# Retuned head loads, plan cost model, row-projection tail, gMLP spatial stage and four-tile conv up-projection

A Trainium2 kernel in Tile, reviewed for correctness before it was run.

## The reference

~~~python
import math
import jax, jax.numpy as jnp
from jax import lax
import numpy as np
D_MODEL = 1024
BATCH = 1
SEQ = 256
DEPTH = 2
N_MIXERS = 2
N_A_LAYERS = (DEPTH + 1) // 2
N_B_LAYERS = DEPTH // 2
GMLP_WIDTH = D_MODEL
GMLP_CHUNK = 128
GMLP_GROUPS = 8
GMLP_GROUP_DIM = GMLP_WIDTH // GMLP_GROUPS
N_HEADS = 16
HEAD_DIM = D_MODEL // N_HEADS
MOBA_BLOCK = 256
MOBA_TOPK = 3
Q_CHUNK = 128
REL_BUCKETS = 32
REL_MAX_DIST = 128
FFN_DIM = 2816
CONV_WIDTH = 3
LN_EPS = 1e-5
DN_ALPHA = (2 * DEPTH) ** 0.25
DN_BETA = (8 * DEPTH) ** -0.25
kernel_name = "hybrid_gmlp_moba_convffn_deepnorm"
def layer_norm(x, g, b):
    xf = x.astype(jnp.float32)
    mu = jnp.mean(xf, axis=-1, keepdims=True)
    var = jnp.mean(jnp.square(xf - mu), axis=-1, keepdims=True)
    y = (xf - mu) * lax.rsqrt(var + LN_EPS)
    return (y * g.astype(jnp.float32) + b.astype(jnp.float32)).astype(x.dtype)
def rel_bucket(dist):
    n = jnp.maximum(dist, 0)
    max_exact = REL_BUCKETS // 2
    nf = jnp.maximum(n, 1).astype(jnp.float32)
    large = max_exact + (jnp.log(nf / max_exact) / math.log(REL_MAX_DIST / max_exact)
                         * (REL_BUCKETS - max_exact)).astype(jnp.int32)
    large = jnp.minimum(large, REL_BUCKETS - 1)
    return jnp.where(n < max_exact, n, large)
def chunked_gmlp(x, w_in, ln_g, ln_b, w_s, b_s, w_out):
    B, S, _ = x.shape
    z = jax.nn.gelu(x @ w_in)
    u, v = jnp.split(z, 2, axis=-1)
    v = layer_norm(v, ln_g, ln_b)
    nc = S // GMLP_CHUNK
    v = v.reshape(B, nc, GMLP_CHUNK, GMLP_GROUPS, GMLP_GROUP_DIM)
    causal = jnp.tril(jnp.ones((GMLP_CHUNK, GMLP_CHUNK), dtype=bool))
    w = jnp.where(causal[None], w_s, jnp.zeros_like(w_s))
    sv = jnp.einsum('gts,bnsgc->bntgc', w, v) + b_s.T[None, None, :, :, None]
    return (u * sv.reshape(B, S, GMLP_WIDTH)) @ w_out
def moba_attention(x, w_qkv, w_o, rel_bias):
    B, S, _ = x.shape
    H, Dh, L = N_HEADS, HEAD_DIM, MOBA_BLOCK
    nb = -(-S // L)
    sp = nb * L
    nq = S // Q_CHUNK
    topk = min(MOBA_TOPK, nb)
    qkv = (x @ w_qkv).reshape(B, S, 3, H, Dh)
    q = jnp.transpose(qkv[:, :, 0], (0, 2, 1, 3)) * (Dh ** -0.5)
    pad = ((0, 0), (0, 0), (0, sp - S), (0, 0))
    k = jnp.pad(jnp.transpose(qkv[:, :, 1], (0, 2, 1, 3)), pad)
    v = jnp.pad(jnp.transpose(qkv[:, :, 2], (0, 2, 1, 3)), pad)
    kb = k.reshape(B, H, nb, L, Dh)
    vb = v.reshape(B, H, nb, L, Dh)
    kbar = jnp.mean(kb.astype(jnp.float32), axis=3).astype(k.dtype)
    bias_hb = rel_bias.T
    qc = jnp.moveaxis(q.reshape(B, H, nq, Q_CHUNK, Dh), 2, 0)
    bi = jnp.arange(B)[:, None, None, None]
    hi = jnp.arange(H)[None, :, None, None]
    hi5 = hi[..., None]
    blk = jnp.arange(nb)
    off = jnp.arange(L)
    def chunk_fn(args):
        c, q_c = args
        t = c * Q_CHUNK + jnp.arange(Q_CHUNK)
        cur = (c * Q_CHUNK) // L
        gate = jnp.einsum('bhqd,bhnd->bhqn', q_c, kbar).astype(jnp.float32)
        gate = jnp.where(blk < cur, gate, -jnp.inf)
        _, idx = lax.top_k(gate, topk)
        sel_ok = idx < cur
        k_sel = kb[bi, hi, idx]
        v_sel = vb[bi, hi, idx]
        k_own = lax.dynamic_index_in_dim(kb, cur, axis=2, keepdims=False)
        v_own = lax.dynamic_index_in_dim(vb, cur, axis=2, keepdims=False)
        s_sel = jnp.einsum('bhqd,bhqjld->bhqjl', q_c, k_sel).astype(jnp.float32)
        s_own = jnp.einsum('bhqd,bhld->bhql', q_c, k_own).astype(jnp.float32)
        d_sel = t[None, None, :, None, None] - (idx[..., None] * L + off)
        d_own = t[:, None] - (cur * L + off)[None, :]
        s_sel = s_sel + bias_hb[hi5, rel_bucket(d_sel)].astype(jnp.float32)
        s_own = s_own + bias_hb[:, rel_bucket(d_own)][None].astype(jnp.float32)
        s_sel = jnp.where(sel_ok[..., None], s_sel, -jnp.inf)
        s_own = jnp.where(d_own >= 0, s_own, -jnp.inf)
        logits = jnp.concatenate([s_sel.reshape(B, H, Q_CHUNK, topk * L), s_own], axis=-1)
        p = jax.nn.softmax(logits, axis=-1)
        p_sel = p[..., :topk * L].reshape(B, H, Q_CHUNK, topk, L).astype(v.dtype)
        p_own = p[..., topk * L:].astype(v.dtype)
        return (jnp.einsum('bhqjl,bhqjld->bhqd', p_sel, v_sel)
                + jnp.einsum('bhql,bhld->bhqd', p_own, v_own))
    o = lax.map(chunk_fn, (jnp.arange(nq, dtype=jnp.int32), qc))
    o = jnp.transpose(o, (1, 0, 3, 2, 4)).reshape(B, S, H * Dh)
    return o @ w_o
def conv_ffn(x, w_up, conv_w, conv_b, w_down):
    S = x.shape[1]
    h = x @ w_up
    hp = jnp.pad(h, ((0, 0), (CONV_WIDTH - 1, 0), (0, 0)))
    hc = conv_b
    for j in range(CONV_WIDTH):
        hc = hc + conv_w[j] * hp[:, j:j + S]
    g, val = jnp.split(hc, 2, axis=-1)
    return (jax.nn.gelu(g) * val) @ w_down
def setup_inputs(seed: int = 0) -> dict:
    key = jax.random.key(seed)
    ks = jax.random.split(key, 20)
    f32 = jnp.float32
    D = D_MODEL
    def nrm(k, shape, scale):
        return jax.random.normal(k, shape, f32) * scale
    return {
        "x": nrm(ks[0], (BATCH, SEQ, D), 1.0),
        "ln_mix_g": 1.0 + nrm(ks[1], (DEPTH, D), 0.01),
        "ln_mix_b": nrm(ks[2], (DEPTH, D), 0.01),
        "ln_ffn_g": 1.0 + nrm(ks[3], (DEPTH, D), 0.01),
        "ln_ffn_b": nrm(ks[4], (DEPTH, D), 0.01),
        "a_w_in": nrm(ks[5], (N_A_LAYERS, D, 2 * GMLP_WIDTH), D ** -0.5),
        "a_ln_g": 1.0 + nrm(ks[6], (N_A_LAYERS, GMLP_WIDTH), 0.01),
        "a_ln_b": nrm(ks[7], (N_A_LAYERS, GMLP_WIDTH), 0.01),
        "a_w_s": nrm(ks[8], (N_A_LAYERS, GMLP_GROUPS, GMLP_CHUNK, GMLP_CHUNK), GMLP_CHUNK ** -0.5),
        "a_b_s": 1.0 + nrm(ks[9], (N_A_LAYERS, GMLP_GROUPS, GMLP_CHUNK), 0.01),
        "a_w_out": nrm(ks[10], (N_A_LAYERS, GMLP_WIDTH, D), GMLP_WIDTH ** -0.5 * DN_BETA),
        "b_w_qkv": nrm(ks[11], (N_B_LAYERS, D, 3 * D), D ** -0.5),
        "b_w_o": nrm(ks[12], (N_B_LAYERS, D, D), D ** -0.5 * DN_BETA),
        "rel_bias": nrm(ks[13], (REL_BUCKETS, N_HEADS), 0.5),
        "f_w_up": nrm(ks[14], (DEPTH, D, 2 * FFN_DIM), D ** -0.5),
        "f_conv_w": nrm(ks[15], (DEPTH, CONV_WIDTH, 2 * FFN_DIM), CONV_WIDTH ** -0.5),
        "f_conv_b": nrm(ks[16], (DEPTH, 2 * FFN_DIM), 0.01),
        "f_w_down": nrm(ks[17], (DEPTH, FFN_DIM, D), FFN_DIM ** -0.5 * DN_BETA),
    }
def reference(x, ln_mix_g, ln_mix_b, ln_ffn_g, ln_ffn_b, a_w_in, a_ln_g, a_ln_b, a_w_s,
              a_b_s, a_w_out, b_w_qkv, b_w_o, rel_bias, f_w_up, f_conv_w, f_conv_b,
              f_w_down):
    for i in range(DEPTH):
        j = i // N_MIXERS
        if i % N_MIXERS == 0:
            y = chunked_gmlp(x, a_w_in[j], a_ln_g[j], a_ln_b[j], a_w_s[j], a_b_s[j], a_w_out[j])
        else:
            y = moba_attention(x, b_w_qkv[j], b_w_o[j], rel_bias)
        x = layer_norm(DN_ALPHA * x + y, ln_mix_g[i], ln_mix_b[i])
        y = conv_ffn(x, f_w_up[i], f_conv_w[i], f_conv_b[i], f_w_down[i])
        x = layer_norm(DN_ALPHA * x + y, ln_ffn_g[i], ln_ffn_b[i])
    return x
_drawn_inputs = setup_inputs
def setup_inputs(seed=0):
    import zlib
    import numpy as np
    out = dict(_drawn_inputs(seed))
    spreads = {}
    factors = {'ln_mix_g': 3.69,
     'ln_mix_b': 3.668,
     'ln_ffn_g': 4.155,
     'ln_ffn_b': 11.53,
     'a_ln_g': 32.497,
     'a_ln_b': 33.491,
     'a_b_s': 23.24,
     'f_conv_b': 8.0}
    for name, (base, spread) in spreads.items():
        noise = np.random.default_rng([zlib.crc32(name.encode()), seed]).standard_normal(out[name].shape)
        drawn = base * np.exp(spread * noise) if base else spread * noise
        out[name] = __import__('jax').numpy.asarray(drawn.astype(out[name].dtype))
    for name, factor in factors.items():
        out[name] = (out[name] * factor).astype(out[name].dtype)
    return out
~~~

## The kernel before

This version passed the check below.

Parts that the change does not touch are left out, as marked.

~~~python
import math
from contextlib import ExitStack
import numpy as np
import concourse.bass as bass
import concourse.tile as tile
from concourse import mybir
from concourse._compat import with_exitstack
from concourse.masks import make_identity
F32 = mybir.dt.float32
F32R = mybir.dt.float32r
AF = mybir.ActivationFunctionType
ALU = mybir.AluOpType
PSUM = bass.MemoryType.PSUM
ENG = mybir.EngineType
P = 128
D = 1024
S = 256
DEPTH = 2
KT = D // P
FFN = 2816
FT = FFN // P
NT = S // P
HEADS = 16
DH = 64
PAIRS = HEADS // 2
GROUPS = 8
BUCKETS = 32
MAX_DIST = 128
EPS = 1e-5
ALPHA = (2 * DEPTH) ** 0.25
MASKED = -1e30
HALF = 512
CH = 2048
SUB = 1024
DIST = 384
BANKS = 8
HEAD = (("a_v", 0, 0, 256), ("xT", 0, 0, 256), ("a_v", 0, 256, 512), ("a_v", 0, 512, 1024), ("xT", 0, 256, 512), ("a_v", 0, 1024, 1536),
        ("a_v", 0, 1536, 2048), ("xT", 0, 512, 768), ("xT", 0, 768, 1024), ("a_v", 1, 0, 1024), ("a_v", 1, 1024, 2048), ("xT", 0, 1024, 1536),
        ("a_v", 2, 0, 1024), ("a_v", 2, 1024, 2048), ("xT", 0, 1536, 2048), ("a_v", 3, 0, 1024), ("a_v", 3, 1024, 2048))
CHUNKS = 5
RAWS = 2
TAIL = 6
T0_WAITS = (4600, 6000)
T1_WAITS = (2600, 3300, 4000, 4700)
REST = 25000
AHEAD = 12000
class Buf:
    def __init__(self, ap, prev=()):
        self.ap, self.prev = ap, list(prev)
        self.ops, self.wr, self.rd = [], {}, {}
class Ring:
    def __init__(self, tiles):
        self.tiles, self.held, self.n = tiles, [None] * len(tiles), 0
    def new(self):
        i = self.n % len(self.tiles)
        self.n += 1
        b = Buf(self.tiles[i], [self.held[i]] if self.held[i] else [])
        self.held[i] = b
        return b
class Op:
    __slots__ = ("i", "eng", "ns", "emit", "deps", "bufs", "fill", "due", "start", "end", "table", "nbytes", "rank")
class Plan:
    LATE = {"pe": 200.0, "act": 140.0, "dve": 130.0, "pool": 200.0, "sp": 910.0}
    def __init__(self):
        self.ops, self.line, self.due = [], 0.0, []
    def op(self, eng, ns, emit, r=(), w=(), fill=False, table=None, nbytes=0, rank=None):
        o = Op()
        o.rank = rank
        o.i, o.eng, o.ns, o.emit, o.fill, o.table, o.nbytes = len(self.ops), eng, ns, emit, fill, table, nbytes
        o.deps, o.bufs = set(), []
        for x in r:
            b, parts = x if isinstance(x, tuple) else (x, (0,))
            for p in parts:
                o.deps.add(b.wr[p])
                b.rd.setdefault(p, []).append(o)
            b.ops.append(o)
        for x in w:
            b, parts = x if isinstance(x, tuple) else (x, (0,))
            for p in parts:
                if p in b.wr:
                    o.deps.add(b.wr[p])
                o.deps.update(b.rd.pop(p, ()))
                b.wr[p] = o
            b.ops.append(o)
            o.bufs.append(b)
        o.deps.discard(o)
        self.ops.append(o)
        if eng == "pe":
            self.line += ns
        return o
    def later(self, ns, fn):
        self.due.append((self.line + ns, len(self.due), fn))
        self.due.sort(key=lambda d: d[:2])
# ... lines 94 to 96 left out
    def emit(self):
# ... lines 98 to 104 left out
        for o in ops:
            o.due = math.inf
            if o.eng == "pe":
                o.due = t
                t += o.ns
        for o in reversed(ops):
            if o.due == math.inf:
                o.due = t
            for d in o.deps:
                d.due = min(d.due, o.due - self.lag(d, o) - (d.ns + (2000.0 if d.eng == "sp" else 0.0)))
        for o in ops:
            if o.rank is not None:
                o.due = o.rank - 1e6
        succ, left = {}, {}
        for o in ops:
            left[o] = len(o.deps)
            for d in o.deps:
                succ.setdefault(d, []).append(o)
        engines = ("pe", "act", "dve", "pool", "sp")
        free = dict.fromkeys(engines, 0.0)
        cand = {e: [] for e in engines}
        bus, table = 0.0, None
        order = []
        bulk = [o for o in ops if o.eng == "pe" and not o.fill]
        nb = 0
        def ready(o):
            return max([0.0] + [d.end + self.lag(d, o) for d in o.deps])
        for o in ops:
            if not left[o]:
                cand[o.eng].append((0.0, o))
        while len(order) < len(ops):
            best = None
            for e in engines:
                c = cand[e]
                if e == "pe":
                    c = [x for x in c if x[1].fill or (nb < len(bulk) and x[1] is bulk[nb])]
                if not c:
                    continue
                s0 = min(max(free[e], r) for r, _ in c)
                now = [x for x in c if max(free[e], x[0]) <= s0 + 1.0]
                if e == "pe":
                    pick = min(now, key=lambda x: (not x[1].fill, x[1].due))
                else:
                    pick = min(now, key=lambda x: x[1].due)
                    for x in c:
                        s = max(free[e], x[0])
                        if x[1].due < pick[1].due and s0 < s < s0 + pick[1].ns and \
                                s + x[1].ns <= pick[1].due and x[1].due < s0 + pick[1].ns:
                            pick = x
                s = max(free[e], pick[0])
                if best is None or s < best[0]:
                    best = (s, e, pick)
            s, e, pick = best
            o = pick[1]
            cand[e].remove(pick)
            if o.eng == "pe" and not o.fill:
                nb += 1
            o.start = s
            if e == "sp":
                bus = max(bus, s + 1100.0) + o.nbytes / 360.0
                free[e] = max(s + 475.0, bus - 1500.0)
                o.end = bus
            else:
                extra = 0.0
                if o.table and o.table != table:
                    extra, table = 1300.0, o.table
                o.end = free[e] = s + o.ns + extra
            order.append(o)
            for x in succ.get(o, ()):
                left[x] -= 1
                if not left[x]:
                    cand[x.eng].append((ready(x), x))
        order.sort(key=lambda o: (o.start, o.i))
        for o in order:
            o.emit()
    def lag(self, d, o):
        if d.eng == o.eng:
            return 0.0 if d.eng == "pe" else 910.0 if d.eng == "sp" else 130.0
        return self.LATE[d.eng] + (150.0 if o.eng == "pe" else 0.0)
def flat(ap):
# ... lines 185 to 189 left out
def trunk_kernel(ctx: ExitStack, tc: tile.TileContext, a: dict, out: bass.AP):
    nc = tc.nc
    plan = Plan()
    sb = ctx.enter_context(tc.tile_pool(name="sb", bufs=1))
    ps = ctx.enter_context(tc.tile_pool(name="ps", bufs=1, space=PSUM))
    dram = ctx.enter_context(tc.tile_pool(name="dram", bufs=1, space=bass.MemoryType.DRAM))
    ctx.enter_context(tc.manual_schedule())
    def tiles(name, n, cols, dtype=F32):
        return [sb.tile([P, cols], dtype, name=f"{name}{i}") for i in range(n)]
    whi, wlo = Ring(tiles("whi", 2 * CHUNKS, SUB, F32R)), Ring(tiles("wlo", 2 * CHUNKS, SUB, F32R))
    raws = Ring(tiles("raw", RAWS, CH))
    xt2 = sb.tile([P, 2 * KT * S], F32R, name="xt2")
    xth, xtl = Ring([xt2[:, :KT * S]]), Ring([xt2[:, KT * S:]])
    xboth = xt2.rearrange("p (x k s) -> p x k s", x=2, k=KT)
    xs_ = tiles("x", NT, D)
    rowring = Ring(tiles("lnrow", 1, 2 * D))
    stat = Ring(tiles("stat", 4, 32))
    smax = Ring(tiles("smax", 8, 4))
    rr = sb.tile([P, 2 * FT * S], F32R, name="rr")
    ff = sb.tile([P, 6 * SUB], F32, name="ff")
    owners = {"rr": [], "ff": []}
    def place(which, at, cols):
        t = rr if which == "rr" else ff
        prev = [b for s, e, b in owners[which] if s < at + cols and at < e]
        b = Buf(t[:, at:at + cols], prev)
        owners[which] = [x for x in owners[which] if not (at <= x[0] and x[1] <= at + cols)] + [(at, at + cols, b)]
        return b
    class Places(Ring):
        def __init__(self, which, ats, cols):
            self.args = [(which, at, cols) for at in ats]
            self.n = 0
        def new(self):
            self.n += 1
            return place(*self.args[(self.n - 1) % len(self.args)])
    x32a, x32b = Places("ff", (4608, 5120), HALF), Places("ff", (5632, 5888), S)
    banks = [ps.tile([P, HALF], F32, name=f"bank{i}") for i in range(BANKS)]
    bank_of = [(i - BANKS, None, False) for i in range(BANKS)]
    state = {"age": 0, "next": 0}
    def bank(long=False):
        i = min((i for i in range(BANKS) if not bank_of[i][2]), key=lambda i: bank_of[i][0])
        old = bank_of[i][1]
        b = Buf(banks[i], [old] if old else [])
# ... lines 232 to 234 left out
    def done_with(b):
        for i in range(BANKS):
            if bank_of[i][1] is b:
                bank_of[i] = (bank_of[i][0], b, False)
    def mms(seq, r, w, fill=False, ns=None):
        for o, l, x, _, _ in seq if ns is None else ():
            n = flat(x)
            ns = (ns or 0.0) + max(107.0, n / 2.4) + 2.5 if l.dtype == F32R else (218.0 if n <= P else n / 0.6 + 5)
        def emit():
            for o, l, x, start, stop in seq:
                nc.tensor.matmul(o, l, x, start=start, stop=stop)
        plan.op("pe", ns, emit, r, w, fill)
    def transposes(seq, r, w):
        def emit():
            for o, x in seq:
                nc.tensor.transpose(o, x, ident.ap)
        plan.op("pe", 110.0 * len(seq), emit, list(r) + [ident], w, True)
    def act(o, x, func, r, w, bias=None, scale=None, accum=None, psum=False, table=None):
        kw = {k: v for k, v in (("bias", bias), ("scale", scale), ("accum_out", accum)) if v is not None}
        ns = (51 if psum else 93) + 0.833 * flat(x) + 93 * (sum(not isinstance(v, float) for v in kw.values()))
        plan.op("act", ns, lambda: nc.scalar.activation(o, x, func, **kw), r, w, table=table)
    def dve(ns, emit, r, w):
        plan.op("dve", ns, emit, r, w)
    def tt(o, x, y, op, r, w):
        dve(70 + 1.04 * flat(x), lambda: nc.vector.tensor_tensor(o, x, y, op=op), r, w)
    def stt(o, x, s, y, op0, op1, r, w):
        dve((70 if isinstance(s, float) else 130) + 1.04 * flat(x),
            lambda: nc.vector.scalar_tensor_tensor(o, x, s, y, op0=op0, op1=op1), r, w)
    def ts(o, x, s1, s2, op0, op1, r, w):
        dve(187 + 0.52 * flat(x), lambda: nc.vector.tensor_scalar(o, x, s1, s2, op0=op0, op1=op1), r, w)
    def load(o, src, w, r=(), nbytes=None, rank=None):
        nbytes = nbytes or flat(o) * P * 4
        plan.op("sp", nbytes / 360.0, lambda: nc.sync.dma_start(o, src), r, w, nbytes=nbytes, rank=rank)
    def split(hi, lo, src, psum=False, by="act"):
        (hb, hp, hv), (lb, lp, lv), (xb, xp, xv) = hi, lo, src
        if by == "dve":
            dve(70 + 0.52 * flat(xv), lambda: nc.vector.tensor_copy(hv, xv), [(xb, xp)], [(hb, hp)])
        else:
            act(hv, xv, AF.Copy, [(xb, xp)], [(hb, hp)], psum=psum)
        tt(lv, xv, hv.bitcast(F32), ALU.subtract, [(xb, xp), (hb, hp)], [(lb, lp)])
    stream = []
    stream += [("a_v", c) for c in range(4)]
    stream += [("a_u", c) for c in range(4)]
    stream += [("a_out", c) for c in range(4)]
    stream += [("f_up0", c) for c in range(FT)]
    stream += [("f_dn0", c) for c in range(FT // 2)]
    stream += [("b_v", c) for c in range(4)]
    stream += [("b_qk", c) for c in range(8)]
    stream += [("b_o", c) for c in range(4)]
    stream += [("f_up1", c) for c in range(FT)]
    stream += [("f_dn1", c) for c in range(FT // 2)]
    where = {s: i for i, s in enumerate(stream)}
    chunks = {}
    head_at, at = {}, 0
    for rank, (kind, i, s, e) in enumerate(HEAD):
        head_at[kind, i, s] = (rank, at, e - s)
        at += (e - s) * P
    def load_head(o, w, kind, i, s):
        rank, at, n = head_at[kind, i, s]
        load(o, bass.AP(tensor=a["head"].tensor, offset=a["head"].offset + at, ap=[[n, P], [1, n]]), w, rank=rank)
    xrows = [Buf(t) for t in xs_]
    def raw_of(i):
        if i == 2:
            early = place("ff", 2560, CH)
        elif i == 3:
            return [(b, b.ap, 0) for b in xrows]
        else:
            early = raws.new()
        return [(early, early.ap[:, s * SUB:(s + 1) * SUB], s * 4) for s in range(2)]
    def prep(i):
        name, c = stream[i]
        raw = raw_of(i)
        if name != "a_v":
            load(raw[0][0].ap, a[name][c], [(raw[0][0], range(8))])
        for _, _, s, e in [h for h in HEAD if h[:2] == (name, c)]:
            b, v, p0 = raw[s // SUB]
            o = s % SUB
            load_head(v[:, o:o + e - s], [(b, range(p0 + o // 256, p0 + (o + e - s) // 256))], name, c, s)
        subs = []
        for s in range(2):
            hi, lo = whi.new(), wlo.new()
            rb, rv, p0 = raw[s]
            pieces = [(0, 256), (256, 512), (512, 1024)] if not i + s else [(0, 512), (512, 1024)] if name == "a_v" or i in FINE else [(0, SUB)]
            for b, e in pieces:
                split((hi, range(b // 256, e // 256), hi.ap[:, b:e]), (lo, range(b // 256, e // 256), lo.ap[:, b:e]),
                      (rb, range(p0 + b // 256, p0 + e // 256), rv[:, b:e]))
            subs.append((hi, lo))
        chunks[i] = subs
    FINE = set()
    for n in ("f_up0", "f_up1"):
        FINE |= set(range(where[n, 0], where[n, 5]))
    def sub(name, c, s):
        return chunks[where[name, c]][s]
    def spent(name, c):
        i = where[name, c] + CHUNKS
        if i < len(stream):
            prep(i)
    def const(name, cols):
        return Buf(sb.tile([P, cols], F32, name=name))
    ident, nhalf = const("ident", P), const("nhalf", 1)
    lncol, convc = const("lncol", 6 * KT), const("convc", DEPTH * 2 * FT * 4)
    plan.op("pool", 400, lambda: make_identity(nc, ident.ap), (), [ident])
    plan.op("dve", 70, lambda: nc.vector.memset(nhalf.ap, -0.5), (), [nhalf])
    def xt_new():
        return xth.new(), xtl.new()
    def xt_view(b):
        return b.ap.rearrange("p (k t c) -> p t k c", t=NT, k=KT)
    xh, xl = xt_new()
    xT32 = place("ff", HALF, KT * S)
    def load_xt(k, n):
        parts, sl = [(t, j) for t in range(NT) for j in range(k, k + n)], slice(k * S, (k + n) * S)
        load_head(xT32.ap[:, sl], [(xT32, parts)], "xT", 0, k * S)
        split((xh, parts, xh.ap[:, sl]), (xl, parts, xl.ap[:, sl]), (xT32, parts, xT32.ap[:, sl]),
              by="dve" if k == 0 else "act")
    zbank = bank()
    zeros = [nc.const_aps.tensor(0.0, (P, n), F32) for n in (P, HALF)]
    mms([(zbank.ap[:, :n], zeros[0], zeros[1][:, :n], True, True) for n in (HALF, HALF - P)], [], [zbank], ns=3000.0)
    prep(0)
    for _, _, s, e in [h for h in HEAD if h[0] == "xT"]:
        load_xt(s // S, (e - s) // S)
    for i in range(1, CHUNKS):
        prep(i)
    xtok = [Buf(b.ap, [b]) for b in xrows]
    QUART = range(4)
    def ln_rows(i):
        b = rowring.new()
        src = a["lnrow"]
        load(b.ap, bass.AP(tensor=src.tensor, offset=src.offset + i * 2 * D, ap=[[0, P], [1, 2 * D]]), [b])
        return b, b.ap.rearrange("p (a d) -> p a d", a=2)
    def load_mixer():
        wsT, bs = place("ff", 3072, SUB), place("ff", 4096, SUB)
        load(wsT.ap, a["wsT"], [wsT])
        v = wsT.ap.rearrange("p (g t) -> p g t", g=GROUPS)
        plan.op("pool", 1100, lambda: nc.gpsimd.affine_select(
            v, v, pattern=[[0, GROUPS], [1, P]], compare_op=ALU.is_ge, fill=0.0, base=0,
            channel_multiplier=-1), [wsT], [wsT])
        load(bs.ap, bass.AP(tensor=a["bs"].tensor, offset=a["bs"].offset, ap=[[0, P], [1, GROUPS * P]]), [bs])
        return (wsT, v), (bs, bs.ap.rearrange("p (g t) -> p g t", g=GROUPS))
    def load_rest():
        for t in range(NT):
            load(xtok[t].ap, a["x"][:, t, :], [(xtok[t], QUART)])
        load(lncol.ap, a["lncol"], [lncol])
        load(convc.ap, a["convc"], [convc])
    def build_bias(at):
        rb, oh, parts = place("ff", at, P), place("ff", at + P, DIST), xth.new()
        pr, ohr = parts.ap[:, :P], parts.ap[:, P:P + DIST]
        load(rb.ap, a["rel_bias"], [rb])
        load(oh.ap, a["onehot"], [oh])
        act(pr, rb.ap, AF.Copy, [rb], [parts])
        act(ohr, oh.ap, AF.Copy, [oh], [(parts, [1])])
        tt(pr[DH:], rb.ap[DH:], pr[DH:].bitcast(F32), ALU.subtract, [rb, parts], [parts])
        b = bank()
        mms([(b.ap[:, :DIST], pr, ohr, True, True)], [(parts, [0, 1])], [b], fill=True)
        row = place("ff", at + P + DIST, DIST)
        dve(400, lambda: nc.vector.tensor_copy(row.ap[:HEADS], b.ap[:HEADS, :DIST]), [b], [row])
        scr = dram.tile([HEADS, DIST], F32, name="rbscr")
        s = Buf(scr)
        load(scr, row.ap[:HEADS], [s], [row], nbytes=32768)
        return s
    def stats(r, x, cuts, sum_into=None):
        st = stat.new()
        s = st.ap[:, :6 * len(cuts)].rearrange("p (a b) -> p a b", b=6)
        for j, (o, n) in enumerate(cuts):
            if sum_into:
                sum_into(j, o, n)
# ... lines 400 to 420 left out
    def ln_back(r, st, mean, rstd, rows, t, li, h, l, waits, wait):
        step = KT // len(waits)
        lc = lncol.ap.rearrange("p (i a k) -> p i a k", i=3, a=2)
        x = r.ap
# ... lines 425 to 434 left out
        def turn(k0):
# ... lines 436 to 442 left out
            parts = [(t, k) for k in range(k0, k0 + step)]
            split((h, parts, xt_view(h)[:, t, k0:k0 + step, :]), (l, parts, xt_view(l)[:, t, k0:k0 + step, :]),
                  (x32, range(step), x32.ap.rearrange("p (k c) -> p k c", k=step)))
            if k0 + step == KT:
                plan.later(wait, rest)
        for wait, k0 in zip(waits, range(0, KT, step)):
            plan.later(wait, lambda k0=k0: turn(k0))
    def rows_step(pieces, hk, lk, r, hi, lo, first, last, shared=False):
        for o, n, b in pieces:
            parts = range(o // 256, (o + n) // 256)
            c = o % HALF if shared else 0
            mms([(b.ap[:, c:c + n], x, w.ap[:, o:o + n], first and j == c == 0, last and j == 2)
                 for j, (x, w) in enumerate([(hk, hi), (hk, lo), (lk, hi)])], r + [(hi, parts), (lo, parts)], [b])
        plan.tick()
    def cols_times(tiles, h, l):
        both = [b.ap.rearrange("p (x s) -> p x s", x=2) for b, _, _ in tiles]
        for i, (b, hi, _) in enumerate(tiles):
            for k in range(KT):
                ks, parts = slice(k * P, (k + 1) * P), [(t, k) for t in range(NT)]
                mms([(both[i], hi.ap[:, ks], xboth[:, :, k, :], k == 0, False)], [(hi, [k // 2]), (h, parts), (l, parts)], [b])
                plan.tick()
        for b, _, lo in tiles:
            for k in range(KT):
                ks, parts = slice(k * P, (k + 1) * P), [(t, k) for t in range(NT)]
                mms([(b.ap[:, :S], lo.ap[:, ks], xboth[:, 0, k, :], False, k == KT - 1)], [(lo, [k // 2]), (h, parts)], [b])
                plan.tick()
    def join(b, c, scale=1.0):
        act(c.ap, b.ap[:, S:], AF.Copy, [b], [c], scale=scale, psum=True)
        if scale == 1.0:
            tt(c.ap, b.ap[:, :S], c.ap, ALU.add, [b, c], [c])
        else:
            stt(c.ap, b.ap[:, :S], scale, c.ap, ALU.mult, ALU.add, [b, c], [c])
    def project_out(name, nk, at, xold, li, rows_i, wait=REST, first=None):
        rows = None if name == "b_o" else ln_rows(rows_i)
        last = li is None
        taken = (first or [bank(True), bank(True)]) + [bank(True), bank(True)]
        pieces = [[(o, HALF, taken[2 * t + o // HALF]) for o in (0, HALF)] for t in range(NT)]
        cuts = [[(0, HALF), (HALF, HALF)], [(0, HALF), (HALF, S), (HALF + S, S)]]
        ends = []
        def step(t, k, which, begin=0, last=nk - 1):
            hi, lo = sub(name, k // 2, k % 2)
            hk, lk, r = at(k, t)
            rows_step(which, hk, lk, r, hi, lo, k == begin, k == last)
        starts = (6 if name == "b_o" else nk - TAIL, nk - TAIL)
        order = [(k, t) for k in range(nk) for t in range(NT) if k < starts[t]]
        if name == "b_o":
            order.sort(key=lambda p: p[1])
        for k, t in order:
            step(t, k, pieces[t][:1])
            step(t, k, pieces[t][1:], last=nk - 1 if t == 0 else starts[t] - 1)
            if t and k % 2:
                spent(name, k // 2)
        res = (None, None) if last else xt_new()
        for t in range(NT):
            r, x = xold[t], xold[t].ap
            def add(o, n, b, by=ALPHA):
                parts = range(o // S, (o + n) // S)
                stt(x[:, o:o + n], x[:, o:o + n], by, b.ap[:, :n], ALU.mult, ALU.add, [(r, parts), b], [(r, parts)])
                done_with(b)
            mine, start = list(pieces[t]), starts[t]
            if t == NT - 1:
                add(*mine.pop())
                ends = [(o, n, bank(True)) for o, n in cuts[t][1:]]
                mine += ends
            for p in mine:
                for k in range(start, nk):
                    if t == 0 and k == nk - 2:
                        plan.tick(AHEAD)
                    step(t, k, [p], begin=start if p in ends else 0)
            if t == NT - 1:
                for k in range(start, nk, 2):
                    spent(name, k // 2)
            rows = rows or ln_rows(rows_i)
            st, mean, rstd = stats(r, x, cuts[t], lambda j, o, n: add(*mine[j], 1.0 if mine[j] in ends else ALPHA))
            if last:
                scaled(r, x, st, mean, rstd, rows, out[t * P:(t + 1) * P, :])
            else:
                ln_back(r, st, mean, rstd, rows, t, li, *res, T0_WAITS if t == 0 else T1_WAITS, wait)
        return res
    def xt_at(h, l):
        return lambda k, t: (xt_view(h)[:, t, k, :], xt_view(l)[:, t, k, :], [(h, [(t, k)]), (l, [(t, k)])])
    def gmlp():
        at = xt_at(xh, xl)
        pieces = [[(o, HALF, bank(True)) for o in (0, HALF)] for _ in range(NT)]
        order = [(k, t) for k in range(4) for t in range(NT)] + [(k, t) for t in range(NT) for k in range(4, KT)]
        v = []
        for o, n in ((0, S), (S, S), (HALF, HALF)):
            for t in range(NT):
                rows_step([(o, n, pieces[t][o // HALF][2])], *at(0, t), *sub("a_v", 0, 0), True, False, True)
        for k, t in order[NT:]:
            rows_step(pieces[t], *at(k, t), *sub("a_v", k // 2, k % 2), False, k == KT - 1)
            if t == NT - 1 and k % 2:
                spent("a_v", k // 2)
            if (k, t) == (3, NT - 1):
                rows = ln_rows(0)
                ws, bs = load_mixer()
            if k == KT - 1:
                vt = place("ff", HALF + t * D, D)
                for o, n, b in pieces[t]:
                    act(vt.ap[:, o:o + n], b.ap, AF.Gelu_apprx_tanh, [b], [(vt, range(o // S, (o + n) // S))],
                        psum=True, table="gelu")
                    done_with(b)
                st, mean, rstd = stats(vt, vt.ap, [(0, HALF), (HALF, HALF)])
                scaled(vt, vt.ap, st, mean, rstd, rows)
                v.append(vt)
        load_rest()
        mh, ml = place("rr", 0, KT * S), place("rr", KT * S, KT * S)
        hv, lv = (b.ap.rearrange("p (k s) -> p k s", k=KT) for b in (mh, ml))
        uring = Places("ff", [0, S, HALF + 2 * D, HALF + 2 * D + S], S)
        yring = Places("ff", range(5120, 6144, S), S)
        us = {}
        def spatial(g):
            b, y = bank(), yring.new()
            mms([(b.ap[:, c * P:(c + 1) * P], v[c].ap[:, g * P:(g + 1) * P], ws[1][:, g, :], True, True)
                 for c in range(NT)], [(v[c], [g // 2]) for c in range(NT)] + [ws[0]], [b], fill=True)
            y3 = y.ap.rearrange("p (c t) -> p c t", c=NT)
            tt(y3, b.ap[:, :S].rearrange("p (c t) -> p c t", c=NT), bs[1][:, g:g + 1, :].to_broadcast([P, NT, P]),
               ALU.add, [b, bs[0]], [y])
            tt(y.ap, y.ap, us[g].ap, ALU.mult, [y, us[g]], [y])
            split((mh, [g], hv[:, g, :]), (ml, [g], lv[:, g, :]), (y, [0], y.ap))
        for g in range(GROUPS):
            b = bank()
            cols_times([(b, *sub("a_u", g // 2, g % 2))], xh, xl)
            if g % 2:
                spent("a_u", g // 2)
            us[g] = uring.new()
            join(b, us[g])
            act(us[g].ap, us[g].ap, AF.Gelu_apprx_tanh, [us[g]], [us[g]], table="gelu")
            if g >= 3:
                spatial(g - 3)
        for g in range(GROUPS - 3, GROUPS):
            plan.later(600 * (g - GROUPS + 4), lambda g=g: spatial(g))
        return lambda k, t: (hv[:, k, t * P:(t + 1) * P], lv[:, k, t * P:(t + 1) * P], [(mh, [k]), (ml, [k])])
    def conv_up(layer, h, l):
        ah, al = place("rr", 0, FT * S), place("rr", FT * S, FT * S)
        av, lv = (b.ap.rearrange("p (f s) -> p f s", f=FT) for b in (ah, al))
        cring = [Places("ff", (j * 2 * S, j * 2 * S + S), S) for j in range(2)]
        gring, yring = Places("ff", (4 * S, 5 * S), S), Places("ff", (6 * S, 8 * S), HALF)
        hring = Places("ff", (3456, 3712, 3968, 4224, 6 * S, 7 * S, 8 * S, 9 * S), S)
        cc = convc.ap.rearrange("p (n f c) -> p n f c", n=DEPTH, c=4)
        name = f"f_up{layer}"
        def gate(i, srcs):
            cs = []
            for j, (b, o) in enumerate(srcs):
                cw, c = cc[:, layer, j * FT + i, :], cring[j].new()
                act(c.ap, o, AF.Identity, [b, convc], [c], bias=cw[:, 3:4], scale=cw[:, 2:3], psum=i < 2)
                for d in (1, 2):
                    stt(c.ap[:, d:], o[:, :S - d], cw[:, 2 - d:3 - d], c.ap[:, d:], ALU.mult, ALU.add, [b, c, convc], [c])
                cs.append(c)
            g = gring.new()
            act(g.ap, cs[0].ap, AF.Gelu_apprx_tanh, [cs[0]], [g], table="gelu")
            tt(g.ap, g.ap, cs[1].ap, ALU.mult, [g, cs[1]], [g])
            split((ah, [i], av[:, i, :]), (al, [i], lv[:, i, :]), (g, [0], g.ap))
        turned = []
        def turn_back(t, y):
            if t == 0:
                turned.extend([bank(), bank()])
            for i in range(2):
                transposes([(turned[i].ap[:, j * S + t * P:j * S + (t + 1) * P],
                             y.ap[:, (2 * i + j) * P:(2 * i + j + 1) * P]) for j in range(2)], [y], [turned[i]])
                if t == NT - 1:
                    gate(i, [(turned[i], turned[i].ap[:, j * S:(j + 1) * S]) for j in range(2)])
        for t in range(NT):
            b = bank()
            for k in range(KT):
                hi, lo = sub(name, k // 4, k // 2 % 2)
                ns, parts = slice(k % 2 * HALF, (k % 2 + 1) * HALF), range(2 * (k % 2), 2 * (k % 2) + 2)
                hk, lk, r = xt_at(h, l)(k, t)
                mms([(b.ap, x, w.ap[:, ns], k == 0 and j == 0, k == KT - 1 and j == 2)
                     for j, (x, w) in enumerate([(hk, hi), (hk, lo), (lk, hi)])], r + [(hi, parts), (lo, parts)], [b])
                if t == NT - 1 and k % 4 == 3:
                    spent(name, k // 4)
                plan.tick()
            plan.tick(AHEAD)
            y = yring.new()
            plan.op("act", 480, lambda y=y, b=b: nc.scalar.copy(y.ap, b.ap), [b], [y])
            plan.later(1000, lambda t=t, y=y: turn_back(t, y))
        for i in range(2, FT):
            pair, srcs = [(bank(), *sub(name, i, j)) for j in range(2)], []
            cols_times(pair, h, l)
            spent(name, i)
            for b, _, _ in pair:
                c = hring.new()
                join(b, c)
                srcs.append((c, c.ap))
            gate(i, srcs)
        return lambda k, t: (av[:, k, t * P:(t + 1) * P], lv[:, k, t * P:(t + 1) * P], [(ah, [k]), (al, [k])])
    def moba(h, l, scr):
        n4 = KT * S
        oh, ol = place("rr", 0, n4), place("rr", n4, n4)
        pw = 2 * (P + S)
        pring = Places("ff", [4352 + x * pw for x in range(2)], pw)
        qkring = [Places("ff", ats, S) for ats in ((0, S, 2 * S), (3 * S, 4 * S))]
        qkparts = [[Ring(tiles(f"qk{n}{j}", c, n, F32R)) for j in range(2)] for n, c in ((P, 3), (S, 2))]
        ering = Places("ff", [5 * S + x * (P + S) for x in range(4)], P + S)
        bring = Places("ff", [5 * S + 4 * (P + S) + x * 2 * S for x in range(3)], 2 * S)
        ohv, olv = (b.ap.rearrange("p (k s) -> p k s", k=KT) for b in (oh, ol))
        v = None
        at = xt_at(h, l)
        pieces = [[(o, HALF, bank(True)) for o in (0, HALF)] for _ in range(NT)]
        for ks in (range(5), range(5, KT)):
            for t in range(NT):
                for k in ks:
                    rows_step(pieces[t], *at(k, t), *sub("b_v", k // 2, k % 2), k == 0, k == KT - 1)
                    if t == NT - 1 and k % 2:
                        spent("b_v", k // 2)
                if ks[0] == 0 and t == 0:
                    plan.tick(AHEAD)
                if ks[0]:
                    if v is None:
                        v = rowring.new()
                        vv = v.ap.rearrange("p (t d) -> p t d", t=NT)
                    for o, n, b in pieces[t]:
                        parts = [(t, i) for i in range(o // P, (o + n) // P)]
                        act(vv[:, t, o:o + n], b.ap, AF.Copy, [b], [(v, parts)], psum=True)
                        done_with(b)
        held, biases = {}, {}
        def project(i, j):
            b, t = bank(), qkring[j].new()
            cols_times([(b, *sub("b_qk", i, j))], h, l)
            n, at2, scale = (P, P, DH ** -0.5) if j == 0 else (S, 0, 1.0)
            join(b, t, scale)
            th, tl = (x.new() for x in qkparts[j])
            split((th, [0], th.ap), (tl, [0], tl.ap), (t, [0], t.ap[:, at2:at2 + n]))
            t = (t, th, tl)
            held.setdefault(i, []).append(t)
            if j == 0:
                biases[i] = bring.new()
                load(biases[i].ap, bass.AP(tensor=scr.ap.tensor, offset=scr.ap.offset + 2 * i * DIST,
                                           ap=[[1, P], [DIST, 2], [1, S]]), [biases[i]], [scr])
            else:
                spent("b_qk", i)
        def scores(i):
            (q0, qh, ql), (k0, kh, kl) = held[i]
# ... lines 677 to 710 left out
        def apply(i):
# ... lines 712 to 718 left out
            return w, [(v, [(0, i), (1, i)]), (pt, [0, 1])], [b]
        def visit(finish, begin):
            parts = [apply(i) for i in finish] + [scores(i) for i in begin]
            mms(*(sum((p[j] for p in parts), []) for j in range(3)), fill=True, ns=700.0 * len(parts) + 200.0)
# ... lines 723 to 813 left out
def kernel(**inputs):
# ... lines 815 to 818 left out
    args = {k[3:]: nc.dram_tensor(k, v.shape, F32, kind="ExternalInput").ap() for k, v in arrays.items()}
    out = nc.dram_tensor("out", (S, D), F32, kind="ExternalOutput").ap()
# ... lines 821 to 825 left out
~~~

## The change

The change shortens the critical path of the two-layer trunk. Head transfers are merged into fewer DMAs, the first xT piece is issued from the ACT queue, and the planner's DMA rate and pick rule are retuned. The first gMLP products are reordered so that the high parts start before the low parts exist, and the spatial stage handles two groups per visit in one PSUM bank. The row projections keep the wide second half running until the last four k-steps, and the conv up-projection works on four column tiles at a time.

~~~diff
--- before.py
+++ after.py
@@ -33,14 +33,15 @@
 CH = 2048
 SUB = 1024
 DIST = 384
 BANKS = 8
-HEAD = (("a_v", 0, 0, 256), ("xT", 0, 0, 256), ("a_v", 0, 256, 512), ("a_v", 0, 512, 1024), ("xT", 0, 256, 512), ("a_v", 0, 1024, 1536),
-        ("a_v", 0, 1536, 2048), ("xT", 0, 512, 768), ("xT", 0, 768, 1024), ("a_v", 1, 0, 1024), ("a_v", 1, 1024, 2048), ("xT", 0, 1024, 1536),
+HEAD = (("a_v", 0, 0, 256), ("xT", 0, 0, 256), ("a_v", 0, 256, 1024), ("xT", 0, 256, 512), ("a_v", 0, 1024, 1536),
+        ("a_v", 0, 1536, 2048), ("xT", 0, 512, 1024), ("a_v", 1, 0, 1024), ("a_v", 1, 1024, 2048), ("xT", 0, 1024, 1536),
         ("a_v", 2, 0, 1024), ("a_v", 2, 1024, 2048), ("xT", 0, 1536, 2048), ("a_v", 3, 0, 1024), ("a_v", 3, 1024, 2048))
 CHUNKS = 5
 RAWS = 2
 TAIL = 6
+NARROW = 4
 T0_WAITS = (4600, 6000)
 T1_WAITS = (2600, 3300, 4000, 4700)
 REST = 25000
 AHEAD = 12000
@@ -144,9 +145,9 @@
                 now = [x for x in c if max(free[e], x[0]) <= s0 + 1.0]
                 if e == "pe":
                     pick = min(now, key=lambda x: (not x[1].fill, x[1].due))
                 else:
-                    pick = min(now, key=lambda x: x[1].due)
+                    pick = min(now, key=lambda x: x[1].due + (x[1].ns if e in ("act", "dve") else 0.0))
                     for x in c:
                         s = max(free[e], x[0])
                         if x[1].due < pick[1].due and s0 < s < s0 + pick[1].ns and \
                                 s + x[1].ns <= pick[1].due and x[1].due < s0 + pick[1].ns:
@@ -160,9 +161,9 @@
             if o.eng == "pe" and not o.fill:
                 nb += 1
             o.start = s
             if e == "sp":
-                bus = max(bus, s + 1100.0) + o.nbytes / 360.0
+                bus = max(bus, s + 1100.0) + o.nbytes / 415.0
                 free[e] = max(s + 475.0, bus - 1500.0)
                 o.end = bus
             else:
                 extra = 0.0
@@ -263,9 +264,9 @@
     def ts(o, x, s1, s2, op0, op1, r, w):
         dve(187 + 0.52 * flat(x), lambda: nc.vector.tensor_scalar(o, x, s1, s2, op0=op0, op1=op1), r, w)
     def load(o, src, w, r=(), nbytes=None, rank=None):
         nbytes = nbytes or flat(o) * P * 4
-        plan.op("sp", nbytes / 360.0, lambda: nc.sync.dma_start(o, src), r, w, nbytes=nbytes, rank=rank)
+        plan.op("sp", nbytes / 415.0, lambda: nc.sync.dma_start(o, src), r, w, nbytes=nbytes, rank=rank)
     def split(hi, lo, src, psum=False, by="act"):
         (hb, hp, hv), (lb, lp, lv), (xb, xp, xv) = hi, lo, src
         if by == "dve":
             dve(70 + 0.52 * flat(xv), lambda: nc.vector.tensor_copy(hv, xv), [(xb, xp)], [(hb, hp)])
@@ -290,9 +291,13 @@
         head_at[kind, i, s] = (rank, at, e - s)
         at += (e - s) * P
     def load_head(o, w, kind, i, s):
         rank, at, n = head_at[kind, i, s]
-        load(o, bass.AP(tensor=a["head"].tensor, offset=a["head"].offset + at, ap=[[n, P], [1, n]]), w, rank=rank)
+        src = bass.AP(tensor=a["head"].tensor, offset=a["head"].offset + at, ap=[[n, P], [1, n]])
+        if rank == 1:
+            plan.op("act", 60.0, lambda: nc.scalar.dma_start(o, src), (), w, rank=rank)
+        else:
+            load(o, src, w, rank=rank)
     xrows = [Buf(t) for t in xs_]
     def raw_of(i):
         if i == 2:
             early = place("ff", 2560, CH)
@@ -347,9 +352,9 @@
         split((xh, parts, xh.ap[:, sl]), (xl, parts, xl.ap[:, sl]), (xT32, parts, xT32.ap[:, sl]),
               by="dve" if k == 0 else "act")
     zbank = bank()
     zeros = [nc.const_aps.tensor(0.0, (P, n), F32) for n in (P, HALF)]
-    mms([(zbank.ap[:, :n], zeros[0], zeros[1][:, :n], True, True) for n in (HALF, HALF - P)], [], [zbank], ns=3000.0)
+    mms([(zbank.ap[:, :n], zeros[0], zeros[1][:, :n], True, True) for n in (HALF, HALF - P)], [], [zbank], ns=2500.0)
     prep(0)
     for _, _, s, e in [h for h in HEAD if h[0] == "xT"]:
         load_xt(s // S, (e - s) // S)
     for i in range(1, CHUNKS):
@@ -488,9 +493,9 @@
         if name == "b_o":
             order.sort(key=lambda p: p[1])
         for k, t in order:
             step(t, k, pieces[t][:1])
-            step(t, k, pieces[t][1:], last=nk - 1 if t == 0 else starts[t] - 1)
+            step(t, k, pieces[t][1:], last=nk - 1 if t == 0 else nk - NARROW - 1)
             if t and k % 2:
                 spent(name, k // 2)
         res = (None, None) if last else xt_new()
         for t in range(NT):
@@ -500,16 +505,21 @@
                 stt(x[:, o:o + n], x[:, o:o + n], by, b.ap[:, :n], ALU.mult, ALU.add, [(r, parts), b], [(r, parts)])
                 done_with(b)
             mine, start = list(pieces[t]), starts[t]
             if t == NT - 1:
-                add(*mine.pop())
+                wide = mine.pop()
                 ends = [(o, n, bank(True)) for o, n in cuts[t][1:]]
                 mine += ends
             for p in mine:
-                for k in range(start, nk):
+                if p in ends[:1]:
+                    for k in range(start, nk - NARROW):
+                        step(t, k, [wide], last=nk - NARROW - 1)
+                    add(*wide)
+                begin = nk - NARROW if p in ends else 0
+                for k in range(begin or start, nk):
                     if t == 0 and k == nk - 2:
                         plan.tick(AHEAD)
-                    step(t, k, [p], begin=start if p in ends else 0)
+                    step(t, k, [p], begin=begin)
             if t == NT - 1:
                 for k in range(start, nk, 2):
                     spent(name, k // 2)
             rows = rows or ln_rows(rows_i)
@@ -525,11 +535,17 @@
         at = xt_at(xh, xl)
         pieces = [[(o, HALF, bank(True)) for o in (0, HALF)] for _ in range(NT)]
         order = [(k, t) for k in range(4) for t in range(NT)] + [(k, t) for t in range(NT) for k in range(4, KT)]
         v = []
+        whl = sub("a_v", 0, 0)
         for o, n in ((0, S), (S, S), (HALF, HALF)):
-            for t in range(NT):
-                rows_step([(o, n, pieces[t][o // HALF][2])], *at(0, t), *sub("a_v", 0, 0), True, False, True)
+            parts, c = range(o // 256, (o + n) // 256), o % HALF
+            for xi, wi in ((0, 0), (1, 0), (0, 1)):
+                for t in range(NT):
+                    hk, lk, r = at(0, t)
+                    b = pieces[t][o // HALF][2]
+                    mms([(b.ap[:, c:c + n], (hk, lk)[xi], whl[wi].ap[:, o:o + n], xi == wi == c == 0, False)],
+                        [r[xi], (whl[wi], parts)], [b])
         for k, t in order[NT:]:
             rows_step(pieces[t], *at(k, t), *sub("a_v", k // 2, k % 2), False, k == KT - 1)
             if t == NT - 1 and k % 2:
                 spent("a_v", k // 2)
@@ -547,32 +563,33 @@
                 v.append(vt)
         load_rest()
         mh, ml = place("rr", 0, KT * S), place("rr", KT * S, KT * S)
         hv, lv = (b.ap.rearrange("p (k s) -> p k s", k=KT) for b in (mh, ml))
-        uring = Places("ff", [0, S, HALF + 2 * D, HALF + 2 * D + S], S)
-        yring = Places("ff", range(5120, 6144, S), S)
+        uat = [0, S, HALF + 2 * D, HALF + 2 * D + S]
+        uring, yring = Places("ff", uat, S), Places("ff", (5120, 5632), HALF)
         us = {}
-        def spatial(g):
-            b, y = bank(), yring.new()
-            mms([(b.ap[:, c * P:(c + 1) * P], v[c].ap[:, g * P:(g + 1) * P], ws[1][:, g, :], True, True)
-                 for c in range(NT)], [(v[c], [g // 2]) for c in range(NT)] + [ws[0]], [b], fill=True)
-            y3 = y.ap.rearrange("p (c t) -> p c t", c=NT)
-            tt(y3, b.ap[:, :S].rearrange("p (c t) -> p c t", c=NT), bs[1][:, g:g + 1, :].to_broadcast([P, NT, P]),
-               ALU.add, [b, bs[0]], [y])
-            tt(y.ap, y.ap, us[g].ap, ALU.mult, [y, us[g]], [y])
-            split((mh, [g], hv[:, g, :]), (ml, [g], lv[:, g, :]), (y, [0], y.ap))
+        VISITS = {3: (0, 1), 7: (2, 3)}
+        def spatial(n):
+            b, y, gs = bank(), yring.new(), range(2 * n, 2 * n + 2)
+            mms([(b.ap[:, (2 * i + c) * P:(2 * i + c + 1) * P], v[c].ap[:, g * P:(g + 1) * P], ws[1][:, g, :], True, True)
+                 for i, g in enumerate(gs) for c in range(NT)], [(v[c], [n]) for c in range(NT)] + [ws[0]], [b], fill=True)
+            for i, g in enumerate(gs):
+                y3, b3 = (x[:, i * S:(i + 1) * S].rearrange("p (c t) -> p c t", c=NT) for x in (y.ap, b.ap))
+                tt(y3, b3, bs[1][:, g:g + 1, :].to_broadcast([P, NT, P]), ALU.add, [b, bs[0]], [(y, [i])])
+            at = slice(2 * n * S, (2 * n + 2) * S)
+            uv = ff[:, uat[2 * n % 4]:uat[2 * n % 4] + 2 * S]
+            tt(y.ap, y.ap, uv, ALU.mult, [(y, [0, 1]), us[gs[0]], us[gs[1]]], [(y, [0, 1])])
+            split((mh, gs, mh.ap[:, at]), (ml, gs, ml.ap[:, at]), (y, [0, 1], y.ap))
         for g in range(GROUPS):
             b = bank()
             cols_times([(b, *sub("a_u", g // 2, g % 2))], xh, xl)
             if g % 2:
                 spent("a_u", g // 2)
             us[g] = uring.new()
             join(b, us[g])
             act(us[g].ap, us[g].ap, AF.Gelu_apprx_tanh, [us[g]], [us[g]], table="gelu")
-            if g >= 3:
-                spatial(g - 3)
-        for g in range(GROUPS - 3, GROUPS):
-            plan.later(600 * (g - GROUPS + 4), lambda g=g: spatial(g))
+            for n in VISITS.get(g, ()):
+                spatial(n)
         return lambda k, t: (hv[:, k, t * P:(t + 1) * P], lv[:, k, t * P:(t + 1) * P], [(mh, [k]), (ml, [k])])
     def conv_up(layer, h, l):
         ah, al = place("rr", 0, FT * S), place("rr", FT * S, FT * S)
         av, lv = (b.ap.rearrange("p (f s) -> p f s", f=FT) for b in (ah, al))
@@ -616,17 +633,19 @@
             plan.tick(AHEAD)
             y = yring.new()
             plan.op("act", 480, lambda y=y, b=b: nc.scalar.copy(y.ap, b.ap), [b], [y])
             plan.later(1000, lambda t=t, y=y: turn_back(t, y))
-        for i in range(2, FT):
-            pair, srcs = [(bank(), *sub(name, i, j)) for j in range(2)], []
-            cols_times(pair, h, l)
-            spent(name, i)
-            for b, _, _ in pair:
-                c = hring.new()
-                join(b, c)
-                srcs.append((c, c.ap))
-            gate(i, srcs)
+        for i in range(2, FT, 2):
+            tiles4 = [(bank(), *sub(name, i + j // 2, j % 2)) for j in range(4)]
+            cols_times(tiles4, h, l)
+            for n in range(2):
+                srcs = []
+                spent(name, i + n)
+                for b, _, _ in tiles4[2 * n:2 * n + 2]:
+                    c = hring.new()
+                    join(b, c)
+                    srcs.append((c, c.ap))
+                gate(i + n, srcs)
         return lambda k, t: (av[:, k, t * P:(t + 1) * P], lv[:, k, t * P:(t + 1) * P], [(ah, [k]), (al, [k])])
     def moba(h, l, scr):
         n4 = KT * S
         oh, ol = place("rr", 0, n4), place("rr", n4, n4)
~~~

## The check

The check is the build for the chip, then a run in the instruction-level simulator with its race detector on. The run must end, and the outputs must be finite and agree with the reference within bounds. The ways it can end:

A. it passes
B. a data race: two accesses to the same memory (SBUF, PSUM or DRAM) that nothing orders, a PSUM bank conflict among them
C. a semaphore race: a wait that different increments can meet, or an increment or clear that is not ordered with a wait and can change what the wait sees
D. deadlock or hang: instructions wait on each other for ever, whether the build finds the cycle, the simulator stops, or the run times out
E. NaN or inf turns up in an output or on the way
F. wrong values: finite, but they differ from the reference by more than the check allows
G. a read of memory that was never written or still holds another tile's data, or an access out of bounds
H. the build refuses the kernel: no space, an operand or instruction that the hardware rules do not allow, or a check of the builder such as low-precision accumulation
I. the chip stops the program with an error

## The review, before the run

Every instruction passes through `plan.op`, is ordered by `deps`, and is emitted into Tile, which adds the semaphores. A fault in order or values therefore likely needs a dependency the plan does not know, a buffer reissued before its last reader is created, or wrong index or flag arithmetic.

**Row projection tail (`NARROW`).** This is the riskiest arithmetic.
- With nk=8, `starts[1]` is 2. The wide half runs k=0,1 in the first loop, then k=2,3 through `range(start, nk - NARROW)`, and stops at `nk - NARROW - 1` = 3.
- The two `ends` start at k=4 (`begin = nk - NARROW`) and stop at 7. For nk=22 the ranges are 0–15, 16–17 and 18–21. Each k is counted once.
- The start flag falls at k=0 for the wide half and at `begin` for the ends.
- `add(*wide)` applies ALPHA before `stats` adds the ends with 1.0, so the residual is scaled once.
- At t=0 `ends` is empty, so `wide` is not touched.
- Weight chunks: the first loop spends only k below `starts[1]`. The rest are spent after all tail steps exist.

**PSUM banks.** The wide bank is now still held when the `ends` are allocated. The long holders are two banks for t=1 plus two ends, four of eight, since t=0's pair was released in its `stats`. `add(*wide)` calls `done_with`, so nothing leaks.

**Conv up-projection.** `range(2, FT, 2)` with FT=22 covers 2..21 in pairs.
- Chunks i and i+1 are both resident, because five are prepared ahead. `spent` follows `cols_times`, so no slot is refilled before its reads are recorded.
- `turned` holds two non-long banks while four tile banks are allocated. Oldest-first selection over eight banks leaves those two alone. `turn_back(1)` fires about 1000 ns into the first group, before the next four allocations.
- `hring` gives the same positions per i as before, and reaches the `yring` area only at i=4.

**Spatial stage.** Four u slots hold g=0..3 until visits 0 and 1 at g=3. Slot 0 is rewritten at g=4, after those reads are recorded.
- `uv` spans 0..512 or 2560..3072. Both are contiguous pairs of `uat`, and n=2,3 wrap to the slots of g=4..7.
- The two `yring` places are 512 wide and alternate. Parts 0 and 1 are both written before the multiply reads them.
- `mh.ap[:, at]` covers 512n..512n+512, which matches `hv[:, g, :]` for g=2n and 2n+1.
- Four single matmuls with start set share a bank on disjoint columns. The Trainium skill's PSUM page says start clears written bits and not data, so all four results survive. The old code did this with two.
- All of `mh` is recorded before `a_out` reads it.

**First gMLP products.** The three products hi·hi, lo·hi and hi·lo are kept.
- `xi == wi == c == 0` is true once per bank: at o=0 for the first and o=512 for the second. Columns 256..512 rely on the bits cleared by the o=0 start, as the old `shared` path did.
- `r[xi]` picks the matching h or l dependency, and the parts match the split pieces.

**Head loads.** `("a_v", 0, 256, 1024)` writes parts 1..3, and `load_xt(2, 2)` finds the key at 512. Total size is unchanged. The host packing is not shown; it has to follow `HEAD`.

**ACT-issued DMA.** The plan models 60 ns, which is too short, but that affects only ordering. Tile makes the consumer wait for the real transfer. The destination is a fresh 256-column range disjoint from its neighbours. The DMA page of the skill lists ACT as a hardware-DGE issuer, so the form is legal.

**Planner.** The new pick key and rates reorder only ready operations. A dependent always starts after its predecessor, so the sorted emission stays topological.

**Capacity and numerics.** No SBUF tile is added. Only summation order changes, and it stays in fp32 with the hi/lo split.

The least trusted place is bank and place reuse across deferred callbacks (`turned`, `ln_back`), followed by the unseen host packing of `head`.

A 88%, B 2%, C 2%, D 2%, E 1%, F 2%, G 1%, H 2%, I 0%.

Forecast: A.

## The result

The version passed the check. It also gave the right result on a Trainium2 chip.

## Which parts matter

Each of these was run through the same check:

- the change without its part at lines 148 to 164 (from `pick = min(now, key=lambda x: x[1].due)`) of the kernel before: passed the check
- the change without its part at lines 267 to 351 (from `plan.op("sp", nbytes / 360.0, lambda: nc.sync.dma_start(o, src), r, w,`) of the kernel before: passed the check

## Why

The version passed, so the dependency bookkeeping and the index arithmetic held up in that run. The reasons below are read from the code. No run isolates the row tail, the spatial stage, the conv tiles or the first gMLP products.

**Row tail.** The second half of t=1 is summed in two stretches.
- With nk=8, `starts[1]` is 2. The wide bank takes k=0,1 in the first loop and k=2,3 in `range(start, nk - NARROW)`. Each end takes k=4..7 from `begin = nk - NARROW`.
- With nk=22 the stretches are 0–15, 16–17 and 18–21.
- `add(*wide)` scales the residual by `ALPHA` before `stats` adds the ends with 1.0. The `(r, parts)` entries order the two.
- If the ends still began at `start`, k=2,3 would be counted twice, giving wrong values (not run).

**Spatial stage.** Four u slots serve eight groups.
- `VISITS = {3: (0, 1), 7: (2, 3)}` records all reads of g=0..3 before `uring.new()` hands slot 0 to g=4.
- A visit to n=0 one trip later would record the overwrite of slot 0 before its read, and whether the plan would still protect the old value rests on lines of `emit` that are left out (not run).
- `uv` takes both slots as one raw slice of `ff`. The plan orders that read after the slots are filled only because `us[gs[0]]` and `us[gs[1]]` are listed as reads.
- Four closed matmuls share one bank on disjoint columns. Each start clears written-bits, not data, and nothing accumulates afterwards.

**First gMLP products.** `xi == wi == c == 0` starts each bank once.
- Columns 256..511 begin as an overwrite because the start at o=0 cleared the whole bank's bits.
- Without the `c` term, the start at o=256 would clear the bits of columns 0..255. On the chip the k=1 product would then overwrite the k=0 sums (not run).

**Conv tiles.** `range(2, FT, 2)` covers 2..21 in pairs.
- `whi` and `wlo` have ten slots each (`2 * CHUNKS`), two to a chunk, which hold chunks i..i+4. `spent` comes after `cols_times`, so the refill sees every reader.
- The two `turned` banks are not marked long, so in the printed part of `bank` only age keeps them from being handed out. Six other banks exist and the first group takes four, which leaves a margin of two. Before the change the margin was four.
- The second transposes and the gates fall due 1000 ns of planned PE time after the t=1 copy is recorded. The first group's matmuls have 512 moving columns and are costed near 216 ns each, so about five reach that point, if `tick` runs callbacks when they fall due.

**Head loads and planner.** The merged `a_v` piece writes parts 1..3, which are the parts that the (256, 512) and (512, 1024) splits read.
- The ACT-issued load is costed at 60 ns, but its consumers depend on it through `xT32`, so the short estimate moves order only.
- `order.sort(key=lambda o: (o.start, o.i))` remains topological, because a successor is ready only after `d.end` plus the lag.
- The two runs with a part left out agree. The check passed without the pick rule and bus-rate part, and without the part holding the load rate, the ACT load and the warm-up matmul cost. Neither part, taken alone, is needed to pass the check.

The evidence does not settle how much margin `turned` really has. The body of `tick`, parts of `emit`, `bank` and `ln_back`, and the host packing of `head` are left out. The pass and the chip result are the evidence for them.

## On a chip

A simulator pass does not show the written-bits that an earlier kernel leaves in PSUM, which the Trainium skill's PSUM page says persist between kernels; the printed code guards against this by opening each bank's sum with a start. The chip result was also right, which supports the ACT-issued load and the shared banks on hardware. Nothing shown says how many chip runs there were.

## The review in hindsight

The forecast was right. It rested in large part on counting the row tail at nk=8 and nk=22 ("Each k is counted once") and by checking that "Slot 0 is rewritten at g=4, after those reads are recorded".

One step could have gone further: "Oldest-first selection over eight banks leaves those two alone" came with the counts (two, four and eight) but not the margin they leave. It is six other banks against four tile banks. The change cut that margin from four to two, and any further bank taken in between would reduce it. The review did name this reuse among its least trusted places.

## What to carry to other kernels

When a change widens a group, count the buffers that are live but not marked as held, and compare with what the wider group takes from an oldest-first pool. When a sum is split over two banks, write out the k-range and the start flag of each stretch for every trip count in use, and check that the residual is scaled once. When a slot ring is read in batches, check that the last read is recorded before the slot is handed out again. Here the planner part and the load part could each be left out on its own and the check still passed; they change order, cost and, for one load, the issuing queue.
